# A change to a kernel

A Trainium2 kernel in Tile for eight cores. Each change is traced through the code before it is run; then its result is given, and at the end why.

## The inputs

From the reference program:

~~~python
D_MODEL = 1024
BATCH = 1
SEQ = 512
DEPTH = 1
RET_HEADS = 4
RET_DK = 256
RET_DV = 512
RET_QK = RET_HEADS * RET_DK
RET_V = RET_HEADS * RET_DV
RET_CHUNK = 128
ROPE_BASE = 10000.0
LRU_WIDTH = 1536
LRU_BLOCKS = 8
LRU_BLOCK = LRU_WIDTH // LRU_BLOCKS
CONV_WIDTH = 4
LRU_C = 8.0
N_GROUPS = 4
EXPERTS_PER_GROUP = 8
N_EXPERTS = N_GROUPS * EXPERTS_PER_GROUP
TOP_K = 2
D_EXPERT = 512
MOE_ROWS = 128
IN_WIDTHS = (RET_QK, RET_QK, RET_V, RET_V, LRU_WIDTH, LRU_WIDTH, 2 * D_MODEL)
LN_EPS = 1e-5
DEEPNORM_ALPHA = (2.0 * DEPTH) ** 0.25
DEEPNORM_BETA = (8.0 * DEPTH) ** -0.25
kernel_name = 'hybrid_retention_rglru_hmoe_deepnorm'
~~~

The reference program's inputs, by name, type and shape, before any split over the cores:

~~~text
x: bfloat16 [1, 512, 1024]
w_in: bfloat16 [1, 1024, 11264]
b_merge: bfloat16 [1, 2048]
conv_w: bfloat16 [1, 4, 1536]
conv_b: bfloat16 [1, 1536]
w_rg_r: bfloat16 [1, 8, 192, 192]
b_rg_r: bfloat16 [1, 1536]
w_rg_i: bfloat16 [1, 8, 192, 192]
b_rg_i: bfloat16 [1, 1536]
lru_lambda: bfloat16 [1, 1536]
w_ret_o: bfloat16 [1, 2048, 1024]
w_lru_o: bfloat16 [1, 1536, 1024]
w_out: bfloat16 [1, 1024, 1024]
ln1_g: bfloat16 [1, 1024]
ln1_b: bfloat16 [1, 1024]
w_group: bfloat16 [1, 1024, 4]
b_group: bfloat16 [1, 4]
w_exp_router: bfloat16 [1, 1024, 32]
b_exp_router: bfloat16 [1, 32]
w_e_gate: bfloat16 [1, 32, 1024, 512]
w_e_up: bfloat16 [1, 32, 1024, 512]
w_e_down: bfloat16 [1, 32, 512, 1024]
ln2_g: bfloat16 [1, 1024]
ln2_b: bfloat16 [1, 1024]
~~~

## The kernel

This version passes the check below. Parts that the changes do not touch are left out, as marked.

~~~python
import numpy as np
import ml_dtypes
import concourse.bass as bass
from concourse import mybir
from concourse.libnrt import CoreAddress, logical_to_physical_core_id
from concourse.replica_groups import get_dma_mask_from_physical
A = mybir.AluOpType
AF = mybir.ActivationFunctionType
F32 = mybir.dt.float32
BF = mybir.dt.bfloat16
U32 = mybir.dt.uint32
X = mybir.AxisListType.X
AX = ("core_a", "core_b", "hbm")
GROUPS = [list(range(8))]
ALPHA = 2.0 ** 0.25
EPS = 1e-5
CAP = 64
FIVE = [mybir.EngineType.PE, mybir.EngineType.Activation, mybir.EngineType.DVE, mybir.EngineType.Pool, mybir.EngineType.SP]
GELU = AF.Gelu_apprx_tanh
def input_shard_spec():
    return {
        "w_e_gate": (None, AX, None, None),
# ... lines 23 to 33 left out
    }
def _decay():
    half = 128
    inv = 10000.0 ** (-np.arange(half, dtype=np.float64) / half)
    n = np.arange(512, dtype=np.float64)
    ang = (np.arange(512, dtype=np.float32)[None, :] * inv.astype(np.float32)[:, None]).astype(np.float64)
    cos, sin = np.cos(ang), np.sin(ang)
    lg = [np.log1p(-(2.0 ** (-5.0 - h))) for h in range(4)]
    return n, cos, sin, lg
def _own_queries(b):
    t = np.arange(512)
    return t[(t // 8) % 2 == b]
def _q_tables():
    n, cos, sin, lg = _decay()
    out = np.zeros((8, 128, 2, 256))
    for c in range(8):
        up = np.exp(lg[c // 2] * n)[None, :]
        own = _own_queries(c % 2)
        out[c, :, 0], out[c, :, 1] = (cos * up)[:, own], (sin * up)[:, own]
    return out.astype(ml_dtypes.bfloat16)
def _k_tables():
    n, cos, sin, lg = _decay()
    out = np.zeros((4, 128, 2, 512))
    for h in range(4):
        dn = np.exp(-lg[h] * n)[None, :] / 16.0
        out[h, :, 0], out[h, :, 1] = cos * dn, sin * dn
    return out.astype(ml_dtypes.bfloat16)
def _mask_tables():
    m = np.arange(128)
    out = np.zeros((2, 128, 64))
    for b in range(2):
        out[b] = m[:, None] <= _own_queries(b)[:64][None, :]
    return out.astype(ml_dtypes.bfloat16)
def _consts_bf():
    p = np.arange(128)
    ident = np.eye(128)
# ... lines 70 to 79 left out
    parts = [ident, ustrict, ones, 0.5 * e16, e32b.reshape(128, 64), iota, 0.5 * e32, a_hi * ident, (ALPHA - a_hi) * ident]
    return np.concatenate(parts, axis=1).astype(ml_dtypes.bfloat16)
def _consts_f32():
    p = np.arange(128)
    avg = (p[:, None] % 64 == p[None, :] % 64) * 0.5
    avg4 = (p[:, None] % 32 == p[None, :] % 32) * 0.25
    res = np.zeros((128, 2, 2, 2, 16))
    for h in range(2):
# ... lines 88 to 93 left out
    iota32 = np.broadcast_to(np.arange(32)[None, :], (128, 32))
    return np.concatenate([np.eye(128), avg, avg4, res.reshape(128, 128), iota32, sgn], axis=1).astype(ml_dtypes.bfloat16)
def _consts_rows():
    p = np.arange(128)
    out = np.zeros((4, 256))
    for q in range(4):
        out[q, 0:128] = p // 32 == q
        out[q, 128:256] = p // 64 == q
    return out.astype(ml_dtypes.bfloat16)
def kernel(tc, ins, outs):
    nc = tc.nc
    pe, ve, ac, gp, sy = nc.tensor, nc.vector, nc.scalar, nc.gpsimd, nc.sync
# ... lines 106 to 111 left out
    rw_d = nc.inline_tensor(_consts_rows(), name="consts_rows")
    ei_d = nc.inline_tensor(np.broadcast_to(np.arange(32, dtype=np.float32).reshape(8, 1, 4), (8, 128, 4)).copy(), name="expert_ids")
    pid = sy.partition_id()
    head = pid // 2
# ... lines 116 to 119 left out
    with ExitStack() as st:
        cp = st.enter_context(tc.sbuf_pool(name="const", bufs=1))
        wp = st.enter_context(tc.sbuf_pool(name="wts", bufs=1))
        ps = st.enter_context(tc.psum_pool(name="ps", bufs=8))
        def bank(dt=F32, w=512, name="ps"):
            return ps.tile([128, w], dt, name=name, tag="ps")
        SD = mybir.DependencyInfo(mybir.DependencyClass.Sync, mybir.DependencyReason.DATA)
        ND = mybir.DependencyInfo(mybir.DependencyClass.NoSync, mybir.DependencyReason.DATA)
        def after(inst, ref):
            tc.add_manual_dep(inst.ins, ref.ins.name, SD)
        rows = cp.tile([10, 192], BF, name="rows")
        for i, nm in ((7, "lru_lambda"), (5, "b_rg_r"), (6, "b_rg_i")):
            ac.dma_start(out=rows[i : i + 1, :], in_=ins[nm][:, :])
        gp.dma_start(out=rows[0:4, :], in_=ins["conv_w"][0])
        gp.dma_start(out=rows[4:5, :], in_=ins["conv_b"][:, :])
        gp.dma_start(out=rows[8:10, 0:128], in_=ins["b_merge"][0].rearrange("(a d) -> a d", a=2))
        idt = cp.tile([128, 128], BF, name="idt")
# ... lines 137 to 139 left out
        xs = ap_.tile([128, 4, 1024], BF, name="xs", tag="T8a")
        for k in range(4):
            sy.dma_start(out=xs[:, k, :], in_=x_d[128 * k : 128 * k + 128, :])
        wl = wp.tile([128, 8, 512], BF, name="wl", tag="E5")
        sy.dma_start(out=wl[:, :, 0:256], in_=w_in[:, :, bass.ds(6144 + 192 * pid, 256)])
        sy.dma_start(out=wl[:, :, 256:512], in_=w_in[:, :, bass.ds(7680 + 192 * pid, 256)])
        wqk = wp.tile([128, 2, 8, 256], BF, name="wqk", tag="W0")
        wv = wp.tile([128, 8, 512], BF, name="wv", tag="W1")
        wg = wp.tile([128, 8, 512], BF, name="wg", tag="W2")
        wmt = wp.tile([128, 2, 8, 256], BF, name="wmt", tag="W3")
# ... lines 150 to 156 left out
        wrg = wp.tile([128, 2, 192], BF, name="wrg")
        wrg1 = wp.tile([128, 2, 192], BF, name="wrg1")
        gp.memset(wrg1[64:128], 0.0)
        for a, nm in enumerate(("w_rg_r", "w_rg_i")):
            sy.dma_start(out=wrg[:, a, :], in_=ins[nm][0, 0, 0:128, :])
            sy.dma_start(out=wrg1[0:64, a, :], in_=ins[nm][0, 0, 128:192, :])
        sy.dma_start(out=kt, in_=kt_d[bass.ds(head, 1), :, :, :].rearrange("o p a n -> p (o a) n"))
        sy.dma_start(out=qt, in_=qt_d[bass.ds(pid, 1), :, :, :].rearrange("o p a n -> p (o a) n"))
# ... lines 165 to 168 left out
        wlo = wp.tile([128, 1024], BF, name="wlo")
        wlo1 = wp.tile([128, 1024], BF, name="wlo1")
# ... lines 171 to 173 left out
        cbt = cp.tile([128, 688], BF, name="cbt")
# ... lines 175 to 182 left out
        wro = wp.tile([128, 4, 1024], BF, name="wro")
        sy.dma_start(out=wro[:], in_=ins["w_ret_o"][0].rearrange("(h t p) n -> h p t n", h=4, p=128)[bass.ds(head, 1)].rearrange("o p t n -> p (o t) n"))
        xo = cp.tile([128, 512], BF, name="xo")
# ... lines 186 to 189 left out
        wo_ = [wp.tile([128, 4, 1024], BF, name=f"wo{i}", tag=f"W{4 + i}") for i in range(2)]
        cf = cp.tile([128, 128 * 4 + 35], F32, name="cf")
        cfb = ap_.tile([128, 128 * 4 + 35], BF, name="cfb", tag="tg")
# ... lines 193 to 195 left out
        lnp = cp.tile([128, 2, 512], BF, name="lnp")
        lnq = cp.tile([128, 2, 256], BF, name="lnq")
        for i in range(2):
            sy.dma_start(out=wo_[i][:], in_=ins["w_out"][0, 512 * i : 512 * i + 512].rearrange("(c p) n -> p c n", p=128))
        identf = cf[:, 0:128]
        avg = cf[:, 128:256]
        avg4 = cf[:, 256:384]
        rsel = cf[:, 384:512].rearrange("p (h u m) -> p h u m", h=2, u=2)
        iota32 = cf[:, 512:544]
        sgn = cf[:, 544:547]
        wrt = cp.tile([128, 8, 36], BF, name="wrt")
        gp.dma_start(out=wrt[:, :, 0:4], in_=ins["w_group"][0].rearrange("(c p) n -> p c n", p=128))
        gp.dma_start(out=wrt[:, :, 4:36], in_=ins["w_exp_router"][0].rearrange("(c p) n -> p c n", p=128))
        rbias = cp.tile([64, 36], BF, name="rbias")
        gp.dma_start(out=rbias[:, 0:4], in_=ins["b_group"][0, :].partition_broadcast(64))
        gp.dma_start(out=rbias[:, 4:36], in_=ins["b_exp_router"][0, :].partition_broadcast(64))
        gbr = cp.tile([16, 128], BF, name="gbr")
        for a, nm in enumerate(("ln1_g", "ln1_b")):
            gp.dma_start(out=gbr[8 * a : 8 * a + 8, :], in_=ins[nm][0].rearrange("(c p) -> c p", p=128))
        eid = cp.tile([128, 4], F32, name="eid")
        sy.dma_start(out=eid[:], in_=ei_d[bass.ds(pid, 1), :, :].rearrange("o p e -> p (o e)"))
# ... lines 217 to 219 left out
        def load_expert(i, ref=None):
            nm, e = order[i]
            w_ = wp.tile([128, 8, 512] if nm != "d" else [128, 4, 1024], BF, name=f"e{nm}{e}", tag=f"E{i}" if i < 6 else f"W{i - 6}")
            d_ = sy.dma_start(out=w_[:], in_=ins[srcs[nm]][0, e].rearrange("(c p) n -> p c n", p=128))
            if len(wdma) >= 2:
                after(d_, wdma[-2])
            if ref is not None:
                after(d_, ref)
            wdma.append(d_)
            wexp[nm, e] = w_
        for i in range(3):
            load_expert(i)
        ioe = cp.tile([128, 64, 16], BF, name="ioe")
        gp.tensor_copy(out=ioe[:], in_=iota.unsqueeze(2).to_broadcast([128, 64, 16]))
        wz = cp.tile([128, 512], BF, name="wz")
        ve.memset(wz[:], 0.0)
        def warm(n, behind=None):
            p_ = bank()
            for i in range(n):
                m_ = pe.matmul(p_[:], lhsT=wz[:, 0:128], rhs=wz[:], start=True, stop=True)
                if behind is not None:
                    tc.add_manual_dep(m_.ins, behind.ins.name, ND)
            return m_
        wtab = cp.tile([128, 2], F32, name="wtab")
        ac.preload_act_table_set("natural_log_exp_and_others")
        warm(7)
        xT = ap_.tile([128, 8, 512], BF, name="xT", tag="T8b")
        for k in range(4):
# ... lines 248 to 251 left out
            if k != 1:
                ve.tensor_copy(out=xT[:, :, 128 * k : 128 * k + 128], in_=src)
            else:
                ac.copy(out=xT[:, :, 128 * k : 128 * k + 128], in_=src)
        par = cp.tile([128, 2, 12], F32, name="par")
        ve.memset(par[:, 1, :], 0.5)
# ... lines 258 to 260 left out
        ve.tensor_copy(out=par[:, 0, 0:10], in_=pp0[:, 0:10])
        ve.tensor_copy(out=par[0:64, 1, 0:8], in_=pp0[0:64, 16:24])
        hb = cp.tile([128, 2, 5], F32, name="hb")
        ve.tensor_scalar(out=hb[:], in0=par[:, :, 5:10], scalar1=0.5, scalar2=None, op0=A.mult)
        lam = par[:, :, 7]
        spt = cp.tile([128, 2, 8], F32, name="spt")
        ab_, ee, w1p, lnw, wm1, rc, y0, cc = (spt[:, :, i] for i in range(8))
        ac.activation(out=ab_, in_=lam, func=AF.Abs)
        ac.activation(out=ee, in_=ab_, func=AF.Exp, scale=-1.0)
        ve.tensor_scalar(out=w1p, in0=ee, scalar1=1.0, scalar2=None, op0=A.add)
        ac.activation(out=lnw, in_=w1p, func=AF.Ln)
        ve.tensor_scalar(out=wm1, in0=w1p, scalar1=1.0, scalar2=1e-30, op0=A.subtract, op1=A.max)
        ve.reciprocal(out=rc, in_=wm1)
        ve.tensor_tensor(out=y0, in0=lnw, in1=ee, op=A.mult)
        ve.tensor_tensor(out=y0, in0=y0, in1=rc, op=A.mult)
        ve.tensor_scalar(out=wm1, in0=lam, scalar1=-1.0, scalar2=0.0, op0=A.mult, op1=A.max)
        ve.tensor_tensor(out=y0, in0=y0, in1=wm1, op=A.add)
        cpos = cp.tile([128, 2], F32, name="cpos")
        cneg = cp.tile([128, 2], F32, name="cneg")
        ve.tensor_scalar(out=cpos[:], in0=y0, scalar1=4.0, scalar2=None, op0=A.mult)
        ve.tensor_scalar(out=cneg[:], in0=y0, scalar1=-4.0, scalar2=None, op0=A.mult)
        lp = []
        for t in range(3):
            p_ = bank()
            for c in range(8):
                st_, sp_ = c == 0, c == 7
                if t == 1:
                    pe.matmul(p_[0:64, :], lhsT=wl[:, c, 128:192], rhs=xT[:, c, :], start=st_, stop=sp_)
                    pe.matmul(p_[64:128, :], lhsT=wl[:, c, 384:448], rhs=xT[:, c, :], start=st_, stop=sp_)
                else:
                    pe.matmul(p_[:], lhsT=wl[:, c, 128 * t : 128 * t + 128], rhs=xT[:, c, :], start=st_, stop=sp_)
            lp.append(p_)
        PT = (128, 64)
        u_ps = (lp[0][:, :], lp[1][0:64, :])
# ... lines 295 to 297 left out
        for t in range(2):
            P = PT[t]
            acc = ap_.tile([P, 512], F32, name=f"uc{t}")
# ... lines 301 to 306 left out
            b_ = ap_.tile([128, 512], BF, name=f"ucb{t}")
            if t == 1:
                gp.memset(b_[64:128], 0.0)
            ac.copy(out=b_[0:P], in_=acc[:])
            uc.append(acc), ucb.append(b_)
        for t in range(2):
            if t == 0:
                gt = ap_.tile([128, 4, 512], F32, name="gt", tag="T8d")
            ac.activation(out=gt[0 : PT[t], t, :], in_=g_ps[t], func=GELU)
            gl.append(gt[0 : PT[t], t, :])
        xTq = ap_.tile([128, 8, 256], BF, name="xTq", tag="xTq")
        for c in range(8):
# ... lines 319 to 322 left out
        gs = ap_.tile([128, 8, 2, 4, 16], BF, name="gs", tag="gs")
# ... lines 324 to 332 left out
        gr = ap_.tile([128, 8, 128], BF, name="gr")
# ... lines 334 to 340 left out
        def rope(w_, rhs, N, tab, nm):
            raw = ap_.tile([128, 2, N], BF, name=f"{nm}raw", tag="rt" if nm == "k" else "qraw")
            p2 = [bank(), bank()] if N == 512 else [bank()] * 2
            for t in range(2):
                o_ = p2[t][:, 0:N] if N == 512 else p2[t][:, N * t : N * t + N]
                for c in range(8):
                    pe.matmul(o_, lhsT=w_[:, c, 128 * t : 128 * t + 128], rhs=rhs[:, c, :], start=c == 0, stop=c == 7)
                if N == 512:
                    ac.copy(out=raw[:, t, :], in_=o_)
            if N != 512:
                ac.copy(out=raw[:], in_=p2[0][:].rearrange("p (t n) -> p t n", t=2))
            rot = ap_.tile([128, 2, N], BF, name=f"{nm}rot")
            t1 = ap_.tile([128, 4, N], BF, name=f"{nm}tmp", tag="tmp")
# ... lines 354 to 357 left out
            ve.tensor_tensor(out=rot[:, 1, :], in0=t1[:, 2, :], in1=t1[:, 1, :], op=A.add)
            return rot
        kr = rope(wk, xT, 512, kt, "k")
        tha = ap_.tile([128, 4, 512], F32, name="tha", tag="T8a")
        th = [[tha[0 : PT[t], 2 * t + a, :] for a in range(2)] for t in range(2)]
        for t in range(2):
            P = PT[t]
            for a in range(2):
                p_ = bank()
                sl = slice(0, 128) if t == 0 else slice(128, 192)
                pe.matmul(p_[0:P, :], lhsT=wrg[:, a, sl], rhs=ucb[0][:], start=True, stop=False)
                pe.matmul(p_[0:P, :], lhsT=wrg1[:, a, sl], rhs=ucb[1][:], start=False, stop=True)
                ac.activation(out=th[t][a], in_=p_[0:P, :], func=AF.Tanh, scale=0.5, bias=hb[0:P, t, a : a + 1])
        av, tv = [], []
        for t in range(2):
            P = PT[t]
            t_ = gt[0:P, 2 + t, :]
            ac.activation(out=t_, in_=th[t][0], func=AF.Tanh, scale=cpos[0:P, t : t + 1], bias=cpos[0:P, t : t + 1])
            tv.append(t_)
        for t in range(2):
            P = PT[t]
            a_ = ap_.tile([P, 512], F32, name=f"a{t}")
            ac.activation(out=a_[:], in_=th[t][0], func=AF.Exp, scale=cneg[0:P, t : t + 1], bias=cneg[0:P, t : t + 1])
            av.append(a_)
        for t in range(2):
            P = PT[t]
# ... lines 384 to 394 left out
            l_ = ap_.tile([128, 512], BF, name=f"lru{t}")
            if t == 1:
                gp.memset(l_[64:128], 0.0)
            ve.tensor_tensor(out=l_[0:P], in0=hs, in1=gl[t], op=A.mult)
            lru.append(l_)
        qr = rope(wq, xTq, 256, qt, "q")
        vs = ap_.tile([128, 4], F32, name="vs")
        vn = ap_.tile([128, 4], F32, name="vn")
        vc = ap_.tile([128, 4, 512], BF, name="vc")
        vr = ap_.tile([128, 4, 512], F32, name="vr", tag="T8c")
# ... lines 405 to 411 left out
        sg = ap_.tile([128, 4, 256], BF, name="sg")
        tg = ap_.tile([128, 4, 256], BF, name="tg", tag="tg")
        for u in range(2):
# ... lines 415 to 425 left out
            )
        def to_owner(recv_t, send_t, pat, stream=None, **sizes):
            with tc.collective(replica_groups=GROUPS, shared_outs=[recv_t], sems=1, stream=stream) as cc_:
                (recv,) = cc_.sems
                inc = cc_.remote_dma_broadcast_einops(recv_t, send_t, remote_sem=recv, rearrange=pat, sizes=sizes or None)
                cc_.wait_inc(recv, inc, acquire=[recv_t])
        sT = ap_.tile([128, 4, 256], BF, name="sT")
        for m in range(4):
            p_ = bank()
            N = 256 - 64 * m
# ... lines 436 to 438 left out
            if N > 64:
                ac.copy(out=sT[:, m, 64 * m + 64 : 256], in_=p_[:, 64:N])
        ls = ap_.tile([128, 4096], BF, name="ls", tag="T8d")
        lr = ap_.tile([128, 4096], BF, name="lr", tag="T8a")
        for k in range(4):
            for hh in range(2):
                p_ = bank()
                pe.matmul(p_[:], lhsT=lru[0][:, 128 * k : 128 * k + 128], rhs=wlo[:, 512 * hh : 512 * hh + 512], start=True, stop=False)
                pe.matmul(p_[:], lhsT=lru[1][:, 128 * k : 128 * k + 128], rhs=wlo1[:, 512 * hh : 512 * hh + 512], start=False, stop=True)
                o_ = ls[:, 1024 * k + 512 * hh : 1024 * k + 512 * hh + 512]
                if hh == 0:
                    ac.copy(out=o_, in_=p_[:])
                else:
                    ls_op = ve.tensor_copy(out=o_, in_=p_[:])
        load_expert(3, ls_op)
        to_owner(lr[:], ls[:], "R (S j) f -> S (R j) f")
        lnr = ap_.tile([4, 1792], BF, name="lnr", tag="tmp")
# ... lines 456 to 458 left out
        ac.dma_start(out=lrow, in_=rw_d[:, :])
        for a, nm in enumerate(("g", "b")):
            ac.dma_start(out=ln1r[:, a, :], in_=ins[f"ln1_{nm}"][0].rearrange("(h f) -> h f", h=2))
            ac.dma_start(out=ln2r[:, a, :], in_=ins[f"ln2_{nm}"][0].rearrange("(q f) -> q f", q=4))
        gbp = bank(BF, 1024)
        pe.transpose(gbp[:, 0:16], gbr[:], ident[0:16, 0:16])
        gbt = cp.tile([128, 2, 8], F32, name="gbt")
        gbb = cp.tile([128, 16], BF, name="gbb")
        ve.tensor_copy(out=gbb[:], in_=gbp[:, 0:16])
        ve.tensor_copy(out=gbt[:], in_=gbp[:, 0:16].rearrange("p (a c) -> p a c", a=2))
        wrg2 = cp.tile([128, 1, 8, 36], F32, name="wrg2")
        for a in range(1):
            gp.tensor_tensor(out=wrg2[:, a], in0=wrt[:], in1=gbt[:, a, :].unsqueeze(2).to_broadcast([128, 8, 36]), op=A.mult)
        rt = ap_.tile([128, 4, 256], BF, name="rt", tag="rt")
        sq = ap_.tile([128, 4, 256], BF, name="sq", tag="tg")
# ... lines 474 to 489 left out
        rs = ap_.tile([128, 2], F32, name="rs")
        mh = cp.tile([128, 8], F32, name="mh")
        ve.memset(mh[:], -0.5)
        ve.memset(mh[:, 4:8], 2.718281828459045)
        ve.tensor_scalar(out=rs[:], in0=pq[:, 0:2], scalar1=4.0 / 512.0, scalar2=4.0 * EPS, op0=A.mult, op1=A.add)
        rstd = ap_.tile([128, 2], F32, name="rstd")
        gp.tensor_tensor(out=rstd[:], in0=rs[:], in1=mh[:, 0:2], op=A.pow)
        rsd = ap_.tile([128, 2048], BF, name="rsd", tag="T8c")
        rr = ap_.tile([128, 2048], BF, name="rr", tag="T8b")
        for i in range(2):
            for hh in range(2):
                p_ = bank()
                for t in range(4):
                    pe.matmul(
                        p_[:], lhsT=rt[:, t, 128 * i : 128 * i + 128], rhs=wro[:, t, 512 * hh : 512 * hh + 512],
                        start=t == 0, stop=t == 3,
                    )
                o_ = rsd[:, 1024 * i + 512 * hh : 1024 * i + 512 * hh + 512]
                if hh == 0:
                    ac.activation(out=o_, in_=p_[:], func=AF.Copy, scale=rstd[:, i : i + 1])
                else:
                    rs_op = ve.tensor_scalar(out=o_, in0=p_[:], scalar1=rstd[:, i : i + 1], scalar2=None, op0=A.mult)
        for i in range(4, 7):
            load_expert(i, rs_op)
        rr_op = to_owner(rr[:], rsd[:], "R (k S j) f -> S (R k j) f", k=2, j=8)
        pcs = bank()
        for a in range(2):
            for c in range(8):
                pe.matmul(
                    pcs[0:64, 36 * a : 36 * a + 36], lhsT=gbb[:, 8 * a + c : 8 * a + c + 1].to_broadcast([128, 64]),
                    rhs=wrt[:, c, :], start=c == 0, stop=c == 7,
                )
        ncs = cp.tile([64, 36], F32, name="ncs")
        cst = cp.tile([64, 36], F32, name="cst")
        ncs_op = ve.tensor_scalar(out=ncs[:], in0=pcs[0:64, 0:36], scalar1=-1.0, scalar2=None, op0=A.mult)
        tc.add_manual_dep(ncs_op.ins, rs_op.ins.name, ND)
        ve.tensor_tensor(out=cst[:], in0=pcs[0:64, 36:72], in1=rbias[:], op=A.add)
        for a in range(2):
            p_ = bank()
            pe.matmul(p_[:], lhsT=lrow[0:2, 128:256], rhs=ln1r[:, a, :], start=True, stop=True)
            ac.copy(out=lnp[:, a, :], in_=p_[:])
        p_ = bank()
        for a in range(2):
            pe.matmul(p_[:, 256 * a : 256 * a + 256], lhsT=lrow[0:4, 0:128], rhs=ln2r[:, a, :], start=True, stop=True)
        ac.copy(out=lnq[:], in_=p_[:].rearrange("p (a f) -> p a f", a=2))
        warm(2)
        pL = bank()
        for c in range(8):
            for k in range(4):
                pe.matmul(
                    pL[:, 64 * c + 16 * k : 64 * c + 16 * k + 16], lhsT=lr[:, 1024 * k + 128 * c : 1024 * k + 128 * c + 128],
                    rhs=e16, start=True, stop=True,
                )
        m1 = ap_.tile([128, 8, 64], F32, name="m1", tag="a0")
        ve.scalar_tensor_tensor(
            out=m1[:], in0=grv[:, 1], scalar=1.0, in1=pL[:].rearrange("p (c t) -> p c t", c=8), op0=A.add, op1=A.mult
        )
        warm(4)
        mT = ap_.tile([128, 8, 64], BF, name="mT", tag="qraw")
        m2 = ap_.tile([128, 8, 64], F32, name="m2", tag="a1")
        for q in range(2):
            pR = bank()
            cs = slice(4 * q, 4 * q + 4)
            for c in range(4 * q, 4 * q + 4):
                for i in range(2):
                    pe.matmul(
                        pR[:, 64 * (c % 4) + 32 * i : 64 * (c % 4) + 32 * i + 32],
                        lhsT=rr[:, 1024 * i + 128 * c : 1024 * i + 128 * c + 128], rhs=e32, start=True, stop=True,
                    )
            m2_op = ve.scalar_tensor_tensor(
                out=m2[:, cs], in0=grv[:, 0, cs], scalar=1.0, in1=pR[:, 0:256].rearrange("p (c t) -> p c t", c=4),
                op0=A.add, op1=A.mult,
            )
            ve.tensor_tensor(out=mT[:, cs], in0=m1[:, cs], in1=m2[:, cs], op=A.add)
        epsc = cp.tile([128, 9], F32, name="epsc")
        ve.memset(epsc[:], 0.0)
        ve.memset(epsc[:, 1:2], EPS)
        def group_stats(zs, ng, mat, nm, behind=()):
            w_ = 3 if ng == 2 else 9
            p_ = bank()
            pe.matmul(p_[:, 0:w_], lhsT=mat, rhs=epsc[:, 0:w_], start=True, stop=False)
            s6 = cp.tile([128, 6 * len(zs)], F32, name=f"s6{nm}")
            mv = cp.tile([128, 10], F32, name=f"mv{nm}")
            if ng == 4:
                ve.memset(mv[:, 5:6], 1.0)
            for i, z in enumerate(zs):
                b_ = ve.bn_stats(out=s6[:, 6 * i : 6 * i + 6], in_=z)
                for ref in behind:
                    tc.add_manual_dep(b_.ins, ref.ins.name, ND)
            ve.bn_aggr(out=mv[:, 0:2], in_=s6[:])
            q_ = cp.tile([128, 12], F32, name=f"q_{nm}")
            if ng == 2:
                ve.tensor_tensor(out=mv[:, 2:3], in0=mv[:, 0:1], in1=sgn[:, 0:1], op=A.mult)
                pe.matmul(p_[:, 0:w_], lhsT=mat, rhs=mv[:, 0:w_], start=False, stop=True)
                ve.tensor_copy(out=q_[:, 0:w_], in_=p_[:, 0:w_])
                v_ = ve.scalar_tensor_tensor(out=q_[:, 10:11], in0=q_[:, 2:3], scalar=q_[:, 2:3], in1=q_[:, 1:2], op0=A.mult, op1=A.add)
            else:
                ve.tensor_tensor(
                    out=mv[:, 2:10].rearrange("p (a b) -> p a b", a=2)[:, :, 0:3], in0=mv[:, 0:1].unsqueeze(2).to_broadcast([128, 2, 3]),
                    in1=sgn.unsqueeze(1).to_broadcast([128, 2, 3]), op=A.mult,
                )
                pe.matmul(p_[:, 0:w_], lhsT=mat, rhs=mv[:, 0:w_], start=False, stop=True)
                ve.tensor_copy(out=q_[:, 0:w_], in_=p_[:, 0:w_])
                v_ = ve.scalar_tensor_tensor(
                    out=q_[:, 1:5], in0=q_[:, 1:5], scalar=1.0, in1=q_[:, 5:9], op0=A.mult, op1=A.mult, accum_out=q_[:, 10:11]
                )
            gp.tensor_tensor(out=q_[:, 11:12], in0=q_[:, 10:11], in1=mh[:, 0:1], op=A.pow)
            return q_[:, 0:1], q_[:, 11:12], v_
        xp = ap_.tile([128, 512], F32, name="xp", tag="uc1")
        pos_ = [bank(), bank()]
        for a in range(2):
            cs = slice(256 * a, 256 * a + 256)
            po = pos_[a][:, 0:256]
            for i in range(2):
                pe.matmul(po, lhsT=aI[i], rhs=xo[:, cs], start=i == 0, stop=False)
            for c in range(8):
                for h in range(2):
                    po_op = pe.matmul(
                        po[64 * h : 64 * h + 64, :], lhsT=mT[:, c, :],
                        rhs=wo_[c // 4][:, c % 4, 512 * h + 256 * a : 512 * h + 256 * a + 256], start=False, stop=c == 7,
                    )
            ac.copy(out=xp[:, cs], in_=po)
        warm(2, po_op)
        mu, rsd1, _ = group_stats([p_[:, 0:256] for p_ in pos_], 2, avg, "a")
        pt = bank()
        for c in range(4):
            pe.transpose(pt[:, 128 * c : 128 * c + 128], xp[:, 128 * c : 128 * c + 128], identf)
        xpT = ap_.tile([128, 4, 128], F32, name="xpT", tag="a0")
        ac.copy(out=xpT[:], in_=pt[:].rearrange("p (c t) -> p c t", c=4))
        pl = bank()
        for c in range(8):
            lg_op = pe.matmul(
                pl[0:64, 0:36], lhsT=xpT[:, c % 4, 64 * (c // 4) : 64 * (c // 4) + 64], rhs=wrg2[:, 0, c, :],
                start=c == 0, stop=c == 7,
            )
        x1 = ap_.tile([128, 512], F32, name="x1", tag="gs")
        ve.scalar_tensor_tensor(out=x1[:], in0=xp[:], scalar=mu, in1=lnp[:, 0, :], op0=A.subtract, op1=A.mult)
        x1h = ap_.tile([128, 512], BF, name="x1h", tag="ucb1")
        for f in range(1):
            fs = slice(256 * f, 256 * f + 256)
            xh_op = ve.scalar_tensor_tensor(out=x1h[:, fs], in0=x1[:, fs], scalar=rsd1, in1=lnp[:, 1, fs], op0=A.mult, op1=A.add)
        xall = ap_.tile([128, 2, 8, 256], BF, name="xall", tag="T8c")
        with tc.collective(replica_groups=GROUPS, shared_outs=[xall[:, 0]], sems=1, stream="x0") as cc_:
# ... lines 633 to 637 left out
        rb = ap_.tile([64, 36], F32, name="rb")
        rb_op = ve.scalar_tensor_tensor(out=rb[:], in0=ncs[:], scalar=mu[0:64, :], in1=pl[0:64, 0:36], op0=A.mult, op1=A.add)
        tc.add_manual_dep(rb_op.ins, xh_op.ins.name, ND)
        fs = slice(256, 512)
        ve.scalar_tensor_tensor(out=x1h[:, fs], in0=x1[:, fs], scalar=rsd1, in1=lnp[:, 1, fs], op0=A.mult, op1=A.add)
        lg = ap_.tile([64, 8 + 32], F32, name="lg")
        ve.memset(lg[:, 4:8], -3e38)
        ve.scalar_tensor_tensor(out=lg[:, 0:4], in0=rb[:, 0:4], scalar=rsd1[0:64, :], in1=cst[:, 0:4], op0=A.mult, op1=A.add)
        ve.scalar_tensor_tensor(out=lg[:, 8:40], in0=rb[:, 4:36], scalar=rsd1[0:64, :], in1=cst[:, 4:36], op0=A.mult, op1=A.add)
        g8 = ap_.tile([64, 8], F32, name="g8")
        gi = ap_.tile([64, 8], U32, name="gi")
        ve.max(out=g8[:], in_=lg[:, 0:8])
        gex = ap_.tile([64, 4], F32, name="gex")
        gd = ap_.tile([64, 4], F32, name="gd")
        gd_op = ve.tensor_scalar(out=gd[:], in0=lg[:, 0:4], scalar1=g8[:, 0:1], scalar2=None, op0=A.subtract)
        gex_op = gp.tensor_tensor(out=gex[:], in0=mh[0:64, 4:8], in1=gd[:], op=A.pow)
        ve.max_index(out=gi[:], in_max=g8[:], in_values=lg[:, 0:8])
        sm = ap_.tile([64, 16], F32, name="sm")
        ve.tensor_copy(out=sm[:, 0:1], in_=gi[:, 0:1])
        pen = ap_.tile([64, 4], F32, name="pen")
        ve.tensor_scalar(out=pen[:], in0=iota32[0:64, 0:4], scalar1=sm[:, 0:1], scalar2=-1e30, op0=A.not_equal, op1=A.mult)
        em = ap_.tile([64, 32], F32, name="em")
# ... lines 660 to 663 left out
        e8 = ap_.tile([64, 8], F32, name="e8")
        ei = ap_.tile([64, 8], U32, name="ei")
        ve.max(out=e8[:], in_=em[:])
        ve.max_index(out=ei[:], in_max=e8[:], in_values=em[:])
        def to_all(recv_t, send_t, pat, stream, **sizes):
            with tc.collective(replica_groups=GROUPS, shared_outs=[recv_t], sems=1, stream=stream) as cc_:
                (recv,) = cc_.sems
                inc = cc_.remote_dma_broadcast_einops(recv_t, send_t, remote_sem=recv, repeat=pat, sizes=sizes)
                cc_.wait_inc(recv, inc, acquire=[recv_t])
        to_all(xall[:, 1], x1h[:, 256:512], "R (q j) f -> S (R j) q f", "x1", j=16)
        ti = ap_.tile([64, 4], F32, name="ti")
        ix = ap_.tile([128, 4, 4], F32, name="ix")
        ti_op = ve.tensor_copy(out=ti[:, 0:2], in_=ei[:, 0:2])
        red_op = ve.tensor_reduce(out=sm[:, 2:3], in_=gex[:], op=A.add, axis=X)
        tc.add_manual_dep(red_op.ins, ti_op.ins.name, ND)
        ve.tensor_tensor(out=sm[:, 6:7], in0=e8[:, 0:1], in1=e8[:, 1:2], op=A.subtract)
        ac.activation(out=sm[:, 7:8], in_=sm[:, 6:7], func=AF.Tanh, scale=0.5)
        ve.reciprocal(out=sm[:, 8:9], in_=sm[:, 2:3])
        ve.tensor_scalar(out=sm[:, 9:10], in0=sm[:, 8:9], scalar1=0.5, scalar2=None, op0=A.mult)
        ve.scalar_tensor_tensor(out=ti[:, 2:3], in0=sm[:, 7:8], scalar=1.0, in1=sm[:, 9:10], op0=A.add, op1=A.mult)
        tw_op = ve.tensor_tensor(out=ti[:, 3:4], in0=sm[:, 8:9], in1=ti[:, 2:3], op=A.subtract)
        to_all(ix[:], ti[:], "R (k j) i -> S (R j) k i", "b", j=16)
        mk = ap_.tile([128, 16], BF, name="mk")
        mt = ap_.tile([128, 8, 4], BF, name="mt")
        ixv = ix[:, :, 0:2].unsqueeze(3).to_broadcast([128, 4, 2, 4])
        ve.tensor_tensor(out=mt[:].rearrange("p (k i) e -> p k i e", i=2), in0=ixv, in1=eid[:].unsqueeze(1).unsqueeze(1).to_broadcast([128, 4, 2, 4]), op=A.is_equal)
        mtv = mt[:].rearrange("p (k i) e -> p i k e", i=2)
        mk_op = ve.tensor_tensor(out=mk[:].rearrange("p (k e) -> p k e", k=4), in0=mtv[:, 0], in1=mtv[:, 1], op=A.add)
        warm(19, lg_op)
        pc = bank()
        pe.matmul(pc[:, 0:16], lhsT=ustrict, rhs=mk[:], start=True, stop=False)
        for k in range(3):
            pe.matmul(
                pc[:, 4 * k + 4 : 16].rearrange("p (a e) -> p a e", e=4), lhsT=ones,
                rhs=mk[:, 4 * k : 4 * k + 4].unsqueeze(1).to_broadcast([128, 3 - k, 4]), start=False, stop=k == 2,
            )
        off = ap_.tile([128, 16], F32, name="off")
        ve.tensor_scalar(out=off[:], in0=mk[:], scalar1=-4096.0, scalar2=4096.0, op0=A.mult, op1=A.add)
        pos = ap_.tile([128, 16], BF, name="pos")
        ve.tensor_tensor(out=pos[:], in0=off[:], in1=pc[:, 0:16], op=A.add)
        sel = ap_.tile([128, 64, 16], BF, name="sel", tag="qrot")
        for a in range(2):
            ks = slice(8 * a, 8 * a + 8)
            sel_op = ve.tensor_tensor(out=sel[:, :, ks], in0=ioe[:, :, ks], in1=pos[:, ks].unsqueeze(1).to_broadcast([128, 64, 8]), op=A.is_equal)
        posf = cp.tile([128, 4, 4], F32, name="posf")
        pf_op = ve.tensor_tensor(out=posf[:].rearrange("p k e -> p (k e)"), in0=off[:], in1=pc[:, 0:16], op=A.add)
        tc.add_manual_dep(pf_op.ins, sel_op.ins.name, ND)
# ... lines 711 to 713 left out
        cnt = cp.tile([128, 9], F32, name="cnt")
        cnu = cp.tile([128, 1], U32, name="cnu")
        ve.tensor_reduce(out=cnt[:, 0:1], in_=pn[:, 0:4], op=A.max, axis=X)
        ve.tensor_scalar(out=cnt[:, 1:8], in0=iota32[:, 1:8], scalar1=float(CAP), scalar2=cnt[:, 0:1], op0=A.mult, op1=A.is_lt)
        ve.tensor_reduce(out=cnt[:, 8:9], in_=cnt[:, 1:8], op=A.add, axis=X)
        ve.tensor_copy(out=cnu[:], in_=cnt[:, 8:9])
        wm_ = ap_.tile([128, 8, 4], BF, name="wm_")
        web = ap_.tile([128, 16], BF, name="web")
        ve.tensor_tensor(
            out=wm_[:].rearrange("p (k i) e -> p k i e", i=2), in0=mt[:].rearrange("p (k i) e -> p k i e", i=2),
            in1=ix[:, :, 2:4].unsqueeze(3).to_broadcast([128, 4, 2, 4]), op=A.mult,
        )
        wmv = wm_[:].rearrange("p (k i) e -> p i k e", i=2)
        ve.tensor_tensor(out=web[:].rearrange("p (k e) -> p k e", k=4), in0=wmv[:, 0], in1=wmv[:, 1], op=A.add)
        selw = ap_.tile([128, 16, 64], BF, name="selw", tag="krot")
        ve.tensor_tensor(out=selw[:].rearrange("p a s -> p s a"), in0=sel[:], in1=web[:].unsqueeze(1).to_broadcast([128, 64, 16]), op=A.mult)
        for i in range(7, 12):
            load_expert(i, tw_op)
        xr_op = gp.tensor_tensor(out=x1[:], in0=x1[:], in1=rsd1.to_broadcast([128, 512]), op=A.mult)
        tc.add_manual_dep(xr_op.ins, sel_op.ins.name, SD)
        gp.tensor_tensor(out=x1[:], in0=x1[:], in1=lnp[:, 1, :], op=A.add)
        xg = ap_.tile([128, 8, 256], BF, name="xg", tag="tmp")
        for i in range(4):
            p_ = bank()
            for b in range(2):
                c = (0, 4, 2, 6)[i] + b
                for k in range(4):
                    pe.matmul(
                        p_[:, 256 * b : 256 * b + 256],
# ... lines 743 to 746 left out
            if i % 2 == 0:
                ve.tensor_copy(out=xg[:, (0, 4, 2, 6)[i] : (0, 4, 2, 6)[i] + 2, :].rearrange("p b (e s) -> p b e s", e=4), in_=p_[:].rearrange("p (b s e) -> p b e s", b=2, e=4))
            else:
                ac.copy(out=xg[:, (0, 4, 2, 6)[i] : (0, 4, 2, 6)[i] + 2, :].rearrange("p b (e s) -> p b e s", e=4), in_=p_[:].rearrange("p (b s e) -> p b e s", b=2, e=4))
        selT = ap_.tile([128, 2, 512], BF, name="selT", tag="sT")
        p_ = bank(BF, 1024)
        swv = selw[:].rearrange("p (k e) s -> p k (e s)", k=4)
        for pr in range(2):
            for k in range(4):
                pe.transpose(p_[:, 512 * pr + 128 * k : 512 * pr + 128 * k + 128], swv[:, k, 128 * pr : 128 * pr + 128], ident)
        ac.copy(out=selT[:], in_=p_[:].rearrange("p (a n) -> p a n", a=2))
        more = nc.values_load(cnu[0:1, 0:1], engines=FIVE, min_val=0, max_val=512 // CAP - 1)
        yb = ap_.tile([128, 2, 1024], BF, name="yb", tag="vc")
        hT = []
        for e in range(4):
            pgu = bank()
            for a, w_ in enumerate((wexp["g", e], wexp["u", e])):
                for f in range(4):
                    o_ = pgu[:, 256 * a + 64 * f : 256 * a + 64 * f + 64]
                    for c in range(8):
                        pe.matmul(
                            o_, lhsT=w_[:, c, 128 * f : 128 * f + 128], rhs=xg[:, c, 64 * e : 64 * e + 64],
                            start=c == 0, stop=c == 7,
                        )
            sl = ap_.tile([128, 256], F32, name="sl", bufs=2)
            ac.activation(out=sl[:], in_=pgu[:, 0:256], func=AF.Silu)
            h_ = ap_.tile([128, 256], BF, name="hT", bufs=4)
            ve.tensor_tensor(out=h_[:], in0=sl[:], in1=pgu[:, 256:512], op=A.mult)
            hT.append(h_)
        def down(pr):
            for hh in range(2):
                py = bank()
# ... lines 779 to 784 left out
                if hh == 0:
                    ac.copy(out=yb[:, pr, 0:512], in_=py[:])
                else:
                    ve.tensor_copy(out=yb[:, pr, 512:1024], in_=py[:])
        def combine(u, pr, banks):
            for i in range(4):
                k, hh = 2 * u + i // 2, i % 2
                pe.matmul(
                    banks[i][:], lhsT=selT[:, pr, 128 * k : 128 * k + 128], rhs=yb[:, pr, 512 * hh : 512 * hh + 512],
                    start=pr == 0, stop=pr == 1,
                )
        yrs, yss = [], []
        down(0)
        pcb = [bank() for _ in range(4)]
        combine(0, 0, pcb)
        down(1)
        for u in range(2):
            ys = ap_.tile([128, 2048], BF, name=f"ys{u}", tag=("T8a", "T8d")[u])
            yr = ap_.tile([128, 2048], BF, name=f"yr{u}", tag=("yr1", "xTq")[u])
            if u == 1:
                pcb = [bank() for _ in range(4)]
                combine(1, 0, pcb)
            combine(u, 1, pcb)
            for i in range(4):
                o_ = ys[:, 512 * i : 512 * i + 512]
                if i == 3 and u == 1:
                    ac.copy(out=o_[:, 0:256], in_=pcb[i][:, 0:256])
                    ve.tensor_copy(out=o_[:, 256:512], in_=pcb[i][:, 256:512])
                elif i % 2 == 0:
                    ac.copy(out=o_, in_=pcb[i][:])
                else:
                    ve.tensor_copy(out=o_, in_=pcb[i][:])
            yss.append(ys)
            yrs.append(yr)
        with tc.If(more > 0):
            with tc.For_i(0, more):
                ve.tensor_scalar(out=posf[:], in0=posf[:], scalar1=float(CAP), scalar2=None, op0=A.subtract)
                with tc.For_i(0, 4) as e_:
                    wgt = [wexp["g", 0], wexp["u", 0], wexp["d", 0]]
                    for w_, nm in zip(wgt, ("w_e_gate", "w_e_up", "w_e_down")):
                        sy.dma_start(out=w_[:], in_=ins[nm][0, bass.ds(e_, 1)].rearrange("o (c p) n -> p (o c) n", p=128))
                    pos_e = ap_.tile([128, 4], BF, name="pos_e")
                    web_e = ap_.tile([128, 4], F32, name="web_e")
                    ve.tensor_copy(out=pos_e[:], in_=posf[:, :, bass.ds(e_, 1)].rearrange("p k o -> p (k o)"))
                    ve.tensor_copy(out=web_e[:], in_=web[:].rearrange("p (k e) -> p k e", k=4)[:, :, bass.ds(e_, 1)].rearrange("p k o -> p (k o)"))
                    sel_e = sel[:, 0:16, :].rearrange("p s a -> p (s a)").rearrange("p (k s) -> p k s", k=4)
                    selw_e = selw[:, 0:4, :]
# ... lines 832 to 850 left out
                    h_ = ap_.tile([128, 4, 64], BF, name="h_e", tag="hT", bufs=4)
                    with tc.For_i(0, 4) as f_:
# ... lines 853 to 859 left out
                        sl = ap_.tile([128, 64], F32, name="sl_e", tag="sl", bufs=2)
# ... lines 861 to 872 left out
                    for u in range(2):
                        for i in range(4):
                            k, hh = 2 * u + i // 2, i % 2
                            p_ = bank()
                            pe.matmul(
                                p_[:], lhsT=selT[0:64, 0, 128 * k : 128 * k + 128], rhs=yb[0:64, 0, 512 * hh : 512 * hh + 512],
                                start=True, stop=True,
                            )
                            o_ = yss[u][:, 512 * i : 512 * i + 512]
                            ve.tensor_tensor(out=o_, in0=o_, in1=p_[:], op=A.add)
        for u in range(2):
            to_owner(yrs[u][:], yss[u][:], "R (S j) f -> S (R j) f", stream=f"y{u}")
        oall = ap_.tile([128, 4, 1024], BF, name="oall", tag="T8b")
        gp.memset(oall[:], 0.0)
        ov = out[0].rearrange("(k t) d -> k t d", k=4)
        prev = ()
        for u in range(2):
            pz = bank()
            for q in range(4):
                pe.matmul(
                    pz[32 * q : 32 * q + 32, 0:256], lhsT=rsel[:, q // 2, u, :], rhs=x1[:, 256 * (q % 2) : 256 * (q % 2) + 256],
                    start=True, stop=False,
                )
            for k in range(2):
                for q in range(4):
                    pe.matmul(
                        pz[32 * q : 32 * q + 32, 0:256], lhsT=e32b[:, k, :],
                        rhs=yrs[u][:, 1024 * k + 256 * q : 1024 * k + 256 * q + 256], start=False, stop=k == 1,
                    )
            mu2, rsd2, v_op = group_stats([pz[:, 0:256]], 4, avg4, f"b{u}", prev)
            o1 = ap_.tile([128, 256], F32, name=f"o1{u}", tag=f"uc{u}")
            ob = ap_.tile([128, 256], BF, name=f"ob{u}", tag=f"ucb{u}")
            o1_op = ve.scalar_tensor_tensor(out=o1[:], in0=pz[:, 0:256], scalar=mu2, in1=lnq[:, 0, :], op0=A.subtract, op1=A.mult)
            tc.add_manual_dep(o1_op.ins, v_op.ins.name, ND)
            ob_op = ve.scalar_tensor_tensor(out=ob[:], in0=o1[:], scalar=rsd2, in1=lnq[:, 1, :], op0=A.mult, op1=A.add)
            prev = (o1_op,)
            mine = oall[:, 2 * u : 2 * u + 2]
            with tc.collective(replica_groups=GROUPS, shared_outs=[mine], sems=2, stream=f"o{u}") as cc_:
                for arm in tc.SwitchCoreId([mybir.EngineType.Pool], n=128):
                    me = arm.logical % 8
                    p_root = logical_to_physical_core_id(arm.logical - me, arm.node_id_4)
                    p_me = logical_to_physical_core_id(arm.logical, arm.node_id_4)
# ... lines 915 to 928 left out
                    if me == 0:
                        total = 0
                        for o_ in range(8):
                            p_o = logical_to_physical_core_id(arm.logical + o_, arm.node_id_4)
                            total += bin(get_dma_mask_from_physical(p_o, p_root)).count("1")
                        for k in range(2):
                            cc_.wait_inc(cc_.sems[k], total, acquire=[oall[:, 2 * u + k]])
            for k in range(2):
                (sy if k == 0 else ac).dma_start(out=ov[2 * u + k], in_=oall[:, 2 * u + k, :])
~~~

## The check

Each version is built for the chip and then run in the instruction-level simulator with its race detector on. The run must end, and the outputs must be finite and agree with the reference within bounds. A version can fail by a data race, a semaphore race, a deadlock, NaN or inf, wrong values, a read of memory that it has not written, or a refusal by the build. The simulator fills memory that was never written with NaN and refuses most reads of bytes that still belong to an earlier tile. Tile gives a tile its slot at its first write; tiles of one tag take their slots in the order in which the code first writes them, while other ready work may be reordered; a deadlock over slots is found when the kernel is built.

## Change 1, to the kernel above

~~~diff
--- before.py
+++ after.py
@@ -509,7 +509,7 @@
                     ac.activation(out=o_, in_=p_[:], func=AF.Copy, scale=rstd[:, i : i + 1])
                 else:
                     rs_op = ve.tensor_scalar(out=o_, in0=p_[:], scalar1=rstd[:, i : i + 1], scalar2=None, op0=A.mult)
-        for i in range(4, 7):
+        for i in range(4, 6):
             load_expert(i, rs_op)
         rr_op = to_owner(rr[:], rsd[:], "R (k S j) f -> S (R k j) f", k=2, j=8)
         pcs = bank()
@@ -564,10 +564,13 @@
         epsc = cp.tile([128, 9], F32, name="epsc")
         ve.memset(epsc[:], 0.0)
         ve.memset(epsc[:, 1:2], EPS)
-        def group_stats(zs, ng, mat, nm, behind=()):
+        def stat_bank(ng, mat):
             w_ = 3 if ng == 2 else 9
             p_ = bank()
             pe.matmul(p_[:, 0:w_], lhsT=mat, rhs=epsc[:, 0:w_], start=True, stop=False)
+            return p_
+        def group_stats(zs, ng, p_, mat, nm, behind=()):
+            w_ = 3 if ng == 2 else 9
             s6 = cp.tile([128, 6 * len(zs)], F32, name=f"s6{nm}")
             mv = cp.tile([128, 10], F32, name=f"mv{nm}")
             if ng == 4:
@@ -580,7 +583,7 @@
             q_ = cp.tile([128, 12], F32, name=f"q_{nm}")
             if ng == 2:
                 ve.tensor_tensor(out=mv[:, 2:3], in0=mv[:, 0:1], in1=sgn[:, 0:1], op=A.mult)
-                pe.matmul(p_[:, 0:w_], lhsT=mat, rhs=mv[:, 0:w_], start=False, stop=True)
+                mm_ = pe.matmul(p_[:, 0:w_], lhsT=mat, rhs=mv[:, 0:w_], start=False, stop=True)
                 ve.tensor_copy(out=q_[:, 0:w_], in_=p_[:, 0:w_])
                 v_ = ve.scalar_tensor_tensor(out=q_[:, 10:11], in0=q_[:, 2:3], scalar=q_[:, 2:3], in1=q_[:, 1:2], op0=A.mult, op1=A.add)
             else:
@@ -588,29 +591,29 @@
                     out=mv[:, 2:10].rearrange("p (a b) -> p a b", a=2)[:, :, 0:3], in0=mv[:, 0:1].unsqueeze(2).to_broadcast([128, 2, 3]),
                     in1=sgn.unsqueeze(1).to_broadcast([128, 2, 3]), op=A.mult,
                 )
-                pe.matmul(p_[:, 0:w_], lhsT=mat, rhs=mv[:, 0:w_], start=False, stop=True)
+                mm_ = pe.matmul(p_[:, 0:w_], lhsT=mat, rhs=mv[:, 0:w_], start=False, stop=True)
                 ve.tensor_copy(out=q_[:, 0:w_], in_=p_[:, 0:w_])
                 v_ = ve.scalar_tensor_tensor(
                     out=q_[:, 1:5], in0=q_[:, 1:5], scalar=1.0, in1=q_[:, 5:9], op0=A.mult, op1=A.mult, accum_out=q_[:, 10:11]
                 )
             gp.tensor_tensor(out=q_[:, 11:12], in0=q_[:, 10:11], in1=mh[:, 0:1], op=A.pow)
-            return q_[:, 0:1], q_[:, 11:12], v_
+            return q_[:, 0:1], q_[:, 11:12], (v_, mm_)
         xp = ap_.tile([128, 512], F32, name="xp", tag="uc1")
         pos_ = [bank(), bank()]
         for a in range(2):
-            cs = slice(256 * a, 256 * a + 256)
-            po = pos_[a][:, 0:256]
+            cs = slice(384 * a, 384 + 128 * a)
+            po = pos_[a][:, 0 : 384 - 256 * a]
             for i in range(2):
                 pe.matmul(po, lhsT=aI[i], rhs=xo[:, cs], start=i == 0, stop=False)
             for c in range(8):
                 for h in range(2):
                     po_op = pe.matmul(
                         po[64 * h : 64 * h + 64, :], lhsT=mT[:, c, :],
-                        rhs=wo_[c // 4][:, c % 4, 512 * h + 256 * a : 512 * h + 256 * a + 256], start=False, stop=c == 7,
+                        rhs=wo_[c // 4][:, c % 4, 512 * h + 384 * a : 512 * h + 384 + 128 * a], start=False, stop=c == 7,
                     )
             ac.copy(out=xp[:, cs], in_=po)
         warm(2, po_op)
-        mu, rsd1, _ = group_stats([p_[:, 0:256] for p_ in pos_], 2, avg, "a")
+        mu, rsd1, _ = group_stats([pos_[0][:, 0:384], pos_[1][:, 0:128]], 2, stat_bank(2, avg), avg, "a")
         pt = bank()
         for c in range(4):
             pe.transpose(pt[:, 128 * c : 128 * c + 128], xp[:, 128 * c : 128 * c + 128], identf)
@@ -727,7 +730,7 @@
         ve.tensor_tensor(out=web[:].rearrange("p (k e) -> p k e", k=4), in0=wmv[:, 0], in1=wmv[:, 1], op=A.add)
         selw = ap_.tile([128, 16, 64], BF, name="selw", tag="krot")
         ve.tensor_tensor(out=selw[:].rearrange("p a s -> p s a"), in0=sel[:], in1=web[:].unsqueeze(1).to_broadcast([128, 64, 16]), op=A.mult)
-        for i in range(7, 12):
+        for i in range(6, 12):
             load_expert(i, tw_op)
         xr_op = gp.tensor_tensor(out=x1[:], in0=x1[:], in1=rsd1.to_broadcast([128, 512]), op=A.mult)
         tc.add_manual_dep(xr_op.ins, sel_op.ins.name, SD)
@@ -807,15 +810,22 @@
             combine(u, 1, pcb)
             for i in range(4):
                 o_ = ys[:, 512 * i : 512 * i + 512]
-                if i == 3 and u == 1:
-                    ac.copy(out=o_[:, 0:256], in_=pcb[i][:, 0:256])
-                    ve.tensor_copy(out=o_[:, 256:512], in_=pcb[i][:, 256:512])
-                elif i % 2 == 0:
+                if i % 2 == 0:
                     ac.copy(out=o_, in_=pcb[i][:])
                 else:
                     ve.tensor_copy(out=o_, in_=pcb[i][:])
             yss.append(ys)
             yrs.append(yr)
+        pzs, sb = [], []
+        for u in range(2):
+            pz = bank()
+            for q in range(4):
+                pe.matmul(
+                    pz[32 * q : 32 * q + 32, 0:256], lhsT=rsel[:, q // 2, u, :], rhs=x1[:, 256 * (q % 2) : 256 * (q % 2) + 256],
+                    start=True, stop=False,
+                )
+            pzs.append(pz)
+            sb.append(stat_bank(4, avg4))
         with tc.If(more > 0):
             with tc.For_i(0, more):
                 ve.tensor_scalar(out=posf[:], in0=posf[:], scalar1=float(CAP), scalar2=None, op0=A.subtract)
@@ -886,20 +896,18 @@
         gp.memset(oall[:], 0.0)
         ov = out[0].rearrange("(k t) d -> k t d", k=4)
         prev = ()
+        warm(4)
         for u in range(2):
-            pz = bank()
-            for q in range(4):
-                pe.matmul(
-                    pz[32 * q : 32 * q + 32, 0:256], lhsT=rsel[:, q // 2, u, :], rhs=x1[:, 256 * (q % 2) : 256 * (q % 2) + 256],
-                    start=True, stop=False,
-                )
+            pz = pzs[u]
             for k in range(2):
                 for q in range(4):
-                    pe.matmul(
+                    fd_ = pe.matmul(
                         pz[32 * q : 32 * q + 32, 0:256], lhsT=e32b[:, k, :],
                         rhs=yrs[u][:, 1024 * k + 256 * q : 1024 * k + 256 * q + 256], start=False, stop=k == 1,
                     )
-            mu2, rsd2, v_op = group_stats([pz[:, 0:256]], 4, avg4, f"b{u}", prev)
+                    if u == 1:
+                        tc.add_manual_dep(fd_.ins, mm_op.ins.name, ND)
+            mu2, rsd2, (v_op, mm_op) = group_stats([pz[:, 0:256]], 4, sb[u], avg4, f"b{u}", prev)
             o1 = ap_.tile([128, 256], F32, name=f"o1{u}", tag=f"uc{u}")
             ob = ap_.tile([128, 256], BF, name=f"ob{u}", tag=f"ucb{u}")
             o1_op = ve.scalar_tensor_tensor(out=o1[:], in0=pz[:, 0:256], scalar=mu2, in1=lnq[:, 0, :], op0=A.subtract, op1=A.mult)
~~~

### Trace

**Step 1. Inventory.**
- Hunk 1: `range(4, 7)` becomes `range(4, 6)`. Expert load 6 (tag W0) leaves the place behind `rs_op`.
- Hunk 2: `stat_bank` takes the bank and opening matmul out of `group_stats`, which gets a `p_` parameter.
- Hunks 3 and 4: the closing matmul is named `mm_`, and the third return value becomes `(v_, mm_)`. The output projection is split 384/128 instead of 256/256, which touches `pos_`, `xp`, `wo_` and the `bn_stats` inputs.
- Hunk 5: load 6 moves behind `tw_op`.
- Hunk 6: the last copy of `ys1` is no longer split. Four banks (`pz` and a stat bank, twice) are opened before `tc.If`.
- Hunk 7: `warm(4)` is added, the opening matmuls go, and the second round's `fd_` gets a NoSync edge to `mm_op`.

**Step 2. Load 6.** The tag is `f"E{i}" if i < 6 else f"W{i - 6}"`, so i=6 takes W0, which `wqk` held. The list `wdma` is still filled 0,1,...,11. At i=6 it has six entries and `wdma[-2]` is load 4; at i=7 it is load 5; at i=11, load 9. Could something read load 6 before the new place? Expert matmuls take `wexp["g", e]` below `load_expert(i, tw_op)`, and so does the overflow loop, so the name exists first. Could the wait on `tw_op` close a cycle? `tw_op` comes from `sm` and `ti`, which come from router logits, not from any expert weight. No cycle follows.

**Step 3. Split of the projection.** For a=0, `slice(384 * a, 384 + 128 * a)` is 0:384, and `0 : 384 - 256 * a` is 0:384. For a=1 they are 384:512 and 0:128. The rhs for h=0, a=0 is 0:384; h=1, a=0 is 512:896; h=0, a=1 is 384:512; h=1, a=1 is 896:1024. Widths agree with `po`, and the union over h and a covers 1024 columns once. 384 fp32 are 1536 bytes, inside one 2 KiB bank. `xo[:, cs]` and `xp[:, cs]` take the same columns, so all 512 columns of `xp` are written before the transposes and `x1`.

Is accumulation right? The i=0 matmul with `start` covers 128 partitions; those for h write partitions 0:64 and 64:128 without it, and the bits are set there. Each a has its own bank.

**Step 4. Unequal statistics.** `bn_stats` now sees 384 and 128 elements, writing `s6[:, 0:6]` and `s6[:, 6:12]`; `bn_aggr` joins them. Would the join weigh both alike? If it did, `mu` would be off. Six numbers per call, twice a count, mean and spread triple, would let the join weigh by count; a join by count gives the mean over 512 exactly. The Trainium skill does not say what the six are, so this stays a residual risk, not a finding. Both widths are even and at most 512.

**Step 5. The stat bank for "a".** The argument `stat_bank(2, avg)` is evaluated before the body, so `bank()` and the opening matmul still come after `pos_` and the warm bank. `epsc` columns 0:3 have been set by both memsets. Parameter order `(zs, 2, p_, avg, "a")` matches the signature. The result is unpacked to `mu, rsd1, _`, and the tuple in `_` is not used.

**Step 6. The early banks: data.** The early `pz` matmul reads `x1`. Is it the finished `x1`? The gp multiply by `rsd1` and the add of `lnp[:, 1, :]` both stand above the expert section, so Tile's dependency tracking orders the matmul behind them. No printed line below writes `x1`. `rsel` is in `cf`, used by name from the start. `stat_bank(4, avg4)` reads `epsc[:, 0:9]`, all of it set.

**Step 7. The early banks: flags.** Four `start=True` matmuls write 32 partitions each at 0, 32, 64 and 96, so each clears only its own quadrant; the PSUM page of the Trainium skill states that the zero region is bank times written quadrants. Later matmuls with `start=False` add there. Could the overflow loop or `warm(4)` clear these bits? They would need the same bank, and a tile's slot is not released until its last accessor, which is after the If. The stat bank is a separate tile and so a separate bank. The partial sums therefore survive the branch, taken or not.

**Step 8. The early banks: slots.** The tag has eight slots. Before the If: `pcb` of u=0 takes four, freed by the four copies; `pcb` of u=1 takes four, freed likewise. Then `pz0`, `sb0`, `pz1`, `sb1` take four. None of the frees depends on these four. Inside the loop four slots remain. The printed combine uses one bank at a time: matmul, then the DVE add frees it. Does another part need five live at once? Lines 832 to 850, 853 to 859 and 861 to 872 are left out, so they are not judged. After the If, `warm(4)` takes a fifth slot, whose only accessors are its own matmuls. No cycle over slots appears in the printed lines.

**Step 9. Copy of `ys1`.** For i=3, `i % 2` is 1, so VectorE copies all 512 columns. i=0 and 2 go to ScalarE. All 2048 columns are written in both rounds before the overflow add and `to_owner`.

**Step 10. The final loop.** At u=0 the edge is skipped, and `mm_op` is bound by `mu2, rsd2, (v_op, mm_op)`. At u=1 each `fd_` is put behind the u=0 `mm_`; the name exists. Both are TensorE instructions, so a NoSync edge is an order on one queue only. Can it cycle? The u=0 `mm_` needs `bn_stats` of `pz0`, which needs `yrs[0]`; nothing there needs `pz1`. The `prev` edge puts the u=1 `bn_stats` behind the u=0 `o1_op`, the same direction. Both `to_owner` calls stand ahead, so neither of their remote waits hangs on this order. PE's queue merely waits for DVE, and DVE has no earlier instruction that needs u=1.

Does the VectorE read of `pz0` meet a PE write in its bank? `fd_` of u=1 writes `pz1`, a different tile, and `mm_` of u=0 writes `sb0`. The group's closing matmul is read by `q_` copy as a true dependence.

**Step 11. Operands and space.** No SBUF tile is added. New matmuls reuse fp32 operands that were already paired, and `warm` reads the zeroed `wz`.

**Step 12. Forecast.** No certain fault appears. The remaining risks are the weighing of unequal `bn_stats` counts, and the hidden overflow body with four free banks. The riskiest new access is the accumulation into `pz` held across the branch; `pz = pzs[u]` keeps the tile, and thus its bank, alive until the last read. A pass is expected.

Verdict before the run: it passes the check (chance of passing: 83 in 100).

### Result

The version deadlocked.

~~~text
concourse.bass_interp.DeadlockException: Deadlock detected!
Tile ps_1459 (needed by I-1424, BassTileConditionalBlock from kernel.py::829) is waiting for a slot of tag 'ps' (without tag= or offset=, a tile's tag is its name) of pool 'ps' (bufs=8); only 4 of that tag's slots are held (by ps_1410, ps_1415, ps_1417, ps_1422), but this control-flow block can't start until as many are free as its body uses.
If the tiles on a line above must be live at the same time, raise bufs= for their tag or give some of them another tag.
Core 0, ins I-1571, InstRemoteDMABroadcastHostgenTriggerAnt from kernel.py::430 deadlocked waiting for instruction I-1546, InstTensorTensor from kernel.py::892 to complete in instruction I-1571
Core 0, ins I-1571, InstRemoteDMABroadcastHostgenTriggerAnt from kernel.py::430 deadlocked waiting for instruction I-1555, InstTensorTensor from kernel.py::892 to complete in instruction I-1571
Core 0, ins I-1572, InstRemoteWaitInc from kernel.py::431 deadlocked waiting for instruction I-1571, InstRemoteDMABroadcastHostgenTriggerAnt from kernel.py::430 to complete in instruction I-1572
Core 0, ins I-1576, InstRemoteDMABroadcastHostgenTriggerAnt from kernel.py::430 deadlocked waitin
~~~

## Trying a fix

The message says that the conditional block cannot start: its body needs tile ps_1459, only four slots of tag 'ps' are held out of bufs=8, and the block waits until as many are free as its body uses. So the body uses at least five. The printed overflow combine alone calls `bank()` eight times. The four held tiles match `pz` and `stat_bank(4, avg4)` for two rounds, opened before `tc.If`. Their last accessors stand after it, so the block waits for slots that only later code frees. Step 8 counted simultaneous lives instead. The lines on I-1571 and I-1572 show exchange work waiting for the block's adds; the message is cut after them. A repair must hold no bank across the If. Opening all four after it, before `to_owner`, keeps them early.

~~~diff
--- before.py
+++ after.py
@@ -817,14 +817,4 @@
             yss.append(ys)
             yrs.append(yr)
-        pzs, sb = [], []
-        for u in range(2):
-            pz = bank()
-            for q in range(4):
-                pe.matmul(
-                    pz[32 * q : 32 * q + 32, 0:256], lhsT=rsel[:, q // 2, u, :], rhs=x1[:, 256 * (q % 2) : 256 * (q % 2) + 256],
-                    start=True, stop=False,
-                )
-            pzs.append(pz)
-            sb.append(stat_bank(4, avg4))
         with tc.If(more > 0):
             with tc.For_i(0, more):
@@ -891,4 +881,14 @@
                             o_ = yss[u][:, 512 * i : 512 * i + 512]
                             ve.tensor_tensor(out=o_, in0=o_, in1=p_[:], op=A.add)
+        pzs, sb = [], []
+        for u in range(2):
+            pz = bank()
+            for q in range(4):
+                pe.matmul(
+                    pz[32 * q : 32 * q + 32, 0:256], lhsT=rsel[:, q // 2, u, :], rhs=x1[:, 256 * (q % 2) : 256 * (q % 2) + 256],
+                    start=True, stop=False,
+                )
+            pzs.append(pz)
+            sb.append(stat_bank(4, avg4))
         for u in range(2):
             to_owner(yrs[u][:], yss[u][:], "R (S j) f -> S (R j) f", stream=f"y{u}")
~~~

With the openings below the If, no 'ps' tile lives across it, as in the passing kernel, so all eight slots can be free for the body. After it, four banks are held and `warm(4)` takes a fifth, leaving three. `x1` and `epsc` are unchanged there. What remains is what the deadlock hid: the unequal `bn_stats` widths, the later load 6 and the edge to `mm_op`. None of these shows a fault in the code, so a pass is likely. Chance of passing: 89 in 100.

The patched version passed the check.

The run confirms that the deadlock goes once no `ps` tile is held across the `If`; the patched version was not run on a chip. That a repair "must hold no bank across the If" is more than the run shows: the message proves only that the body uses more than four of the eight slots, and no version with one to three banks held was run. Both rounds still open before the exchange and the unequal split stays, but the opening matmuls can no longer run ahead of the conditional block. The late place of load 6 and the edge to `mm_op` passed with the rest and were not tested alone.

## Why change 1 failed

The deciding rule is the message's own: a control-flow block claims the slots of its whole body before it starts. The ring closes through the exchange: the holders' last accesses need `yrs[u]`, `to_owner` fills it from `yss[u]`, and the block's `ve.tensor_tensor(out=o_, in0=o_, in1=p_[:], op=A.add)` rewrites `yss[u]`. Before the change, `pz` and the statistics bank were opened only after the block.

On a chip. The build stops while the instructions are being ordered, so no program exists and nothing reaches a chip.

The trace in hindsight. Step 8 went wrong: "Inside the loop four slots remain. The printed combine uses one bank at a time". It assumed that the body takes banks one by one as outside a block, so that four would serve. The printed code showed four tiles held from above the `If` to below it, eight `bank()` calls in one loop of the body, and a path from the block through `yss` and `to_owner` to the holders' release. Step 8 asked only whether earlier frees depend on the four tiles, never whether the block does, so its "No cycle over slots appears in the printed lines" did not hold. Step 7 saw that the slot is "not released until its last accessor, which is after the If" and drew only the good half from it. Step 10's "nothing there needs `pz1`" overlooked that `yrs[0]` comes through the block, which waits for slots that `pz1` helps to hold. Step 12's "No certain fault appears" falls. On step 4's unequal `bn_stats`, the patched version keeps the 384/128 split and passes the check.

To carry over. When tiles are opened before a Tile conditional block and last used after it, subtract them from the tag's `bufs` and compare the rest with what the whole body claims at its start, not with what it needs at one moment; then see whether the tiles' release depends on the block.
